# A change to a kernel

A Trainium2 kernel in raw Bass. Each change is traced through the code before it is run; then its result is given, and at the end why.

## The inputs

From the reference program:

~~~python
D_MODEL = 1024
BATCH = 1
SEQ = 256
DEPTH = 2
GROUP_WIDTH = D_MODEL // 2
D_MIX = 3 * GROUP_WIDTH
ATTN_HEADS = 4
ATTN_HEAD_DIM = GROUP_WIDTH // (2 * ATTN_HEADS)
Q_BLOCK = 128
SSD_HEAD_DIM = 64
SSD_HEADS = GROUP_WIDTH // SSD_HEAD_DIM
SSD_GROUPS = 2
SSD_STATE = 128
SSD_CONV = 4
SSD_CHUNK = 128
SSD_XBC = GROUP_WIDTH + 2 * SSD_GROUPS * SSD_STATE
SC_WIDTH = GROUP_WIDTH
SC_CONV = 3
D_FF = 2816
N_EXPERTS = 8
TOP_K = 2
D_FF_EXPERT = 3584
MOE_BLOCK = 256
EPS = 1e-6
QK_WIDTH = ATTN_HEADS * 2 * ATTN_HEAD_DIM
IN_WIDTHS = (QK_WIDTH, QK_WIDTH, ATTN_HEADS * 2 * ATTN_HEAD_DIM,
             GROUP_WIDTH, SSD_XBC, SSD_HEADS,
             SC_WIDTH, SC_WIDTH, SC_WIDTH)
IN_COLS = sum(IN_WIDTHS)
IN_SPLITS = tuple(int(v) for v in np.cumsum(IN_WIDTHS)[:-1])
kernel_name = 'hymba_style_diffattn_ssd_shortconv_moe'
~~~

The reference program's inputs, by name, type and shape:

~~~text
x: float32 [1, 256, 1024]
c: float32 [1, 1024]
w_mod: float32 [2, 1024, 6144]
b_mod: float32 [2, 6144]
norm_mix_pre: float32 [2, 1024]
norm_mix_post: float32 [2, 1024]
norm_ffn_pre: float32 [2, 1024]
norm_ffn_post: float32 [2, 1024]
w_in: float32 [2, 1024, 4616]
w_out: float32 [2, 1536, 1024]
lambda_qk: float32 [2, 4, 64]
attn_subln: float32 [2, 128]
ssd_conv_w: float32 [2, 4, 1024]
ssd_conv_b: float32 [2, 1024]
ssd_dt_bias: float32 [2, 8]
ssd_a_log: float32 [2, 8]
ssd_d: float32 [2, 8]
ssd_norm: float32 [2, 512]
sconv_w: float32 [2, 3, 512]
ffn_w1: float32 [1, 1024, 2816]
ffn_w3: float32 [1, 1024, 2816]
ffn_w2: float32 [1, 2816, 1024]
moe_router: float32 [1, 1024, 8]
moe_w1: float32 [1, 8, 1024, 3584]
moe_w3: float32 [1, 8, 1024, 3584]
moe_w2: float32 [1, 8, 3584, 1024]
~~~

## The kernel

This version passes the check below. Parts that the changes do not touch are left out, as marked.

~~~python
import math
from contextlib import ExitStack
import concourse.bass as bass
from concourse import mybir
ALU = mybir.AluOpType
ACT = mybir.ActivationFunctionType
AX = mybir.AxisListType
F32 = mybir.dt.float32
F32R = mybir.dt.float32r
I32 = mybir.dt.int32
U32 = mybir.dt.uint32
P = 128
EPS = 1e-6
NEG = -1e30
D = 1024
SEQ = 256
DEPTH = 2
GW = D // 2
HEADS = 4
HD = GW // (2 * HEADS)
SH, SP_, SG, SN = 8, 64, 2, 128
XBC = GW + 2 * SG * SN
SCONV, CCONV = 3, 4
FF = 2816
NE = 8
FE = 3584
KT = D // P
TT = SEQ // P
NM = 6 * KT
OFF = dict(q=0, k=GW, v=2 * GW, z=3 * GW, xbc=4 * GW, dt=4 * GW + XBC)
OFF["gb"] = OFF["dt"] + SH
OFF["gc"] = OFF["gb"] + GW
OFF["u"] = OFF["gc"] + GW
SLOT = 2048
RING = 7
STAGES = 3
JSTAGES = 6
LEAD = 3
FCH = 512
NCH = FE // FCH
JOB_SLOTS = NCH * 6
EXTRA = 3
NJOB = NE + EXTRA
NQ = FF // 256
NMOD = NM // 2
FIRST_MOD = 2 * KT // 2
OUTS = [("xbc", 0), ("xbc", 1), ("xbc", 2), ("xbc", 3), ("q", 0), ("q", 1), ("k", 0), ("k", 1),
        ("v", 0), ("v", 1), ("gc", 0), ("gc", 1), ("u", 0), ("u", 1), ("gb", 0), ("gb", 1),
        ("z", 0), ("z", 1)]
NOUT = len(OUTS)
TOKEN_MAJOR = ("v", "z")
WOUT_ORDER = [4, 5, 2, 3, 0, 1]
NU = HEADS * TT
AFTER_OUT = {
    0: [("dt", 0), ("conv", 0)], 1: [("conv", 1)], 2: [("conv", 2)], 3: [("conv", 3), ("cum", 0)],
    5: [("tok", 0)], 7: [("decay", 0)],
    9: [("ssd", 0), ("soft", 0)],
    10: [("decay", 1), ("soft", 1), ("pt", 0)],
    11: [("pv", 0), ("soft", 2), ("pt", 1)],
    12: [("ssd", 1), ("pv", 1), ("soft", 3), ("pt", 2)],
    13: [("pv", 2), ("soft", 4), ("pt", 3)],
    14: [("pv", 3), ("soft", 5), ("pt", 4)],
    15: [("sconv", 0), ("pv", 4), ("soft", 6), ("pt", 5)],
    16: [("pv", 5), ("soft", 7), ("pt", 6)],
    17: [("pv", 6), ("ssdnorm", 0), ("pt", 7)],
}
def schedule():
    s = []
    staged = [DEPTH * (NOUT + len(WOUT_ORDER)) + 3 * NQ]
    def split(l=0):
        if staged[0]:
            staged[0] -= 1
            s.append(("split", l, 0))
    def mods(l, a, b):
        for i in range(a, b):
            s.append(("mod", l, i))
            s.append(("modcol", l, i))
    mods(0, 0, FIRST_MOD)
    s.append(("modfin", 0, 0))
    for _ in range(LEAD):
        split()
    next_mod = 0
    for l in range(DEPTH):
        s.append(("norm", l, 0))
        m = FIRST_MOD if l == 0 else next_mod
        first = m
        for i in range(NOUT):
            s.append(("out", l, i))
            split(l)
            if first < m <= NMOD:
                s.append(("modcol", l, m - 1))
            if m < NMOD:
                s.append(("mod", l, m))
            m += 1
            s.extend((name, l, j) for name, j in AFTER_OUT.get(i, []))
        s.append(("modfin", l, 1))
        for n in range(len(WOUT_ORDER)):
            if n == 1:
                s.append(("pv", l, 7))
                s.append(("ssdT", l, 0))
            if n == 3:
                s.append(("attn", l, 0))
            if n == 4:
                s.append(("grow", l, 0))
            s.append(("wout", l, n))
            split(l)
        s.append(("post", l, 0))
        s.append(("norm", l, 1))
        s.append(("grow", l, 1))
        if l == 0:
            for q in range(NQ + 1):
                if q < NQ:
                    s.append(("up", l, q))
                    split(l)
                    s.append(("gate", l, q))
                    split(l)
                if q:
                    s.append(("down", l, q - 1))
                    split(l)
                if q:
                    mods(1, next_mod, next_mod + 2)
                    next_mod += 2
                    if next_mod == FIRST_MOD:
                        s.append(("modfin", 1, 0))
            s.append(("post", l, 1))
    return s
RMS = ["pre_mix", "ssd", "attn", "post_mix", "pre_ffn", "post_ffn"]
RMS_OF = dict(pre_mix=D, ssd=GW // SG, attn=2 * HD, post_mix=D, pre_ffn=D, post_ffn=D)
def lam_init(layer):
    return 0.8 - 0.6 * math.exp(-0.3 * layer)
def build(nc, x, c, w_mod, b_mod, norm_mix_pre, norm_mix_post, norm_ffn_pre, norm_ffn_post,
          w_in, w_out, lambda_qk, attn_subln, ssd_conv_w, ssd_conv_b, ssd_dt_bias,
          ssd_a_log, ssd_d, ssd_norm, sconv_w, ffn_w1, ffn_w3, ffn_w2,
          moe_router, moe_w1, moe_w3, moe_w2, out):
    def k_rows(w, k0, nk, col, n):
        return w.rearrange("(t p) n -> p t n", p=P)[:, k0:k0 + nk, col:col + n]
    def out_slot(l, i):
        kind, half = OUTS[i]
        if kind in TOKEN_MAJOR:
            return k_rows(w_in[l], half * 4, 4, OFF[kind], 512)
        return k_rows(w_in[l], 0, KT, OFF[kind] + 256 * half, 256)
    SCHED = schedule()
    of_step = {"out": out_slot,
               "wout": lambda l, n: k_rows(w_out[l], 2 * WOUT_ORDER[n], 2, 0, D),
               "up": lambda l, q: k_rows(ffn_w1[0], 0, KT, q * 256, 256),
               "gate": lambda l, q: k_rows(ffn_w3[0], 0, KT, q * 256, 256),
               "down": lambda l, q: k_rows(ffn_w2[0], 2 * q, 2, 0, D)}
    staged_src = [of_step[name](l, i) for name, l, i in SCHED if name in of_step]
    ND = len(staged_src)
    stream = []
    n_mod = n_st = 0
    for name, l, i in SCHED:
        if name == "mod":
            stream.append((True, n_mod, k_rows(w_mod[l], 0, KT, i * 256, 256)))
            n_mod += 1
        elif name == "split":
            stream.append((False, n_st, staged_src[n_st]))
            n_st += 1
    NS = len(stream)
    stream_of = [n for n, (is_mod, _, _) in enumerate(stream) if not is_mod]
    stream_of_mod = [n for n, (is_mod, _, _) in enumerate(stream) if is_mod]
    assert n_st == ND and not any(m for m, _, _ in stream[-RING:])
    JOB = []
    for _ch in range(NCH + 1):
        if _ch < NCH:
            JOB += [("w1", _ch, 0), ("w1", _ch, 1), ("w3", _ch, 0), ("w3", _ch, 1)]
        if _ch:
            JOB += [("w2", _ch - 1, 0), ("w2", _ch - 1, 1)]
    assert len(JOB) == JOB_SLOTS and JOB_SLOTS % RING == 0 and JOB_SLOTS % JSTAGES == 0
    w1_v = moe_w1[0].rearrange("e (t p) n -> e p t n", p=P)
    w3_v = moe_w3[0].rearrange("e (t p) n -> e p t n", p=P)
    w2_v = moe_w2[0].rearrange("e (t p) n -> e p t n", p=P)
    def job_source(e, kind, ch, half):
        if kind == "w2":
            return w2_v[bass.ds(e, 1), :, ch * 4 + half * 2:ch * 4 + half * 2 + 2, :].rearrange("e p t n -> (e p) t n")
        v = w1_v if kind == "w1" else w3_v
        return v[bass.ds(e, 1), :, half * 4:half * 4 + 4, ch * FCH:(ch + 1) * FCH].rearrange("e p t n -> (e p) t n")
    with ExitStack() as ctx:
        def sb(name, shape, dt=F32, stack=ctx):
            return stack.enter_context(nc.sbuf_tensor(name, shape, dt))
        def sem(name):
            return ctx.enter_context(nc.semaphore(name))
        with ExitStack() as loading:
            ring = sb("weight_ring", [P, RING, SLOT], F32, loading)
        ring_lo = sb("lo_ring", [P, RING, SLOT], F32R)
        st_hi = [sb(f"stage_hi{i}", [P, SLOT], F32R) for i in range(STAGES)]
        x_tok = sb("x_tok", [P, TT, D])
        xn = sb("xn", [P, TT, D])
        h_hi = sb("h_hi", [P, KT, SEQ], F32R)
        h_lo = sb("h_lo", [P, KT, SEQ], F32R)
        qk = sb("qk", [P, KT, SEQ])
        praw = sb("praw", [P, 3, P])
        pcol = sb("pcol", [P, 3 * P])
        gate_row = sb("gate_row", [P, D])
        modc = sb("modc", [P, DEPTH, NM])
        acol = sb("acol", [P, DEPTH, 2, KT])
        gcol = sb("gcol", [P, DEPTH, 2, KT])
        subc = sb("subc", [P, DEPTH])
        macc = sb("macc", [P, 2, 256])
        c_act = sb("c_act", [P, KT])
        ident = sb("ident", [P, P])
        ones = sb("ones", [P, P])
        upper = sb("upper", [P, P])
        strict = sb("strict", [P, P])
        maskT = sb("maskT", [P, P])
        maskq = sb("maskq", [P, 2, P])
        iota = sb("iota", [P, P])
        neghalf = sb("neghalf", [P, 8])
        small = sb("small", [P, 3, DEPTH * SH])
        lamq = sb("lamq", [P, DEPTH, 4, HD])
        lamp = sb("lamp", [P, DEPTH, 2, HD])
        lams = sb("lams", [P, DEPTH, 2])
        lame = sb("lame", [P, DEPTH, 2])
        nlam = sb("nlam", [P, DEPTH])
        aexp = sb("aexp", [P, DEPTH * SH])
        wdt = sb("wdt", [P, DEPTH, KT, SH])
        wrt = sb("wrt", [P, KT, NE])
        sumsq = sb("sumsq", [P, DEPTH * len(RMS), 8])
        msq = sb("msq", [P, DEPTH * len(RMS), 8])
        rstd = sb("rstd", [P, DEPTH * len(RMS), 8])
        lix = sb("lix", [P, TT, NE], U32)
        ejob = sb("ejob", [P, NJOB], I32)
# ... lines 223 to 226 left out
        PADX = CCONV - 1
        PADU = SCONV - 1
# ... lines 229 to 272 left out
        a_hi = m("a_hi", [P, 4, P], F32R)
        a_lo = m("a_lo", [P, 4, P], F32R)
        y_e = m("y_e", [P, D])
        sel = m("sel", [P, TT, P], F32R)
        selg = m("selg", [P, TT, P])
        selgT = m("selgT", [P, TT, P])
        lg, lmx, oh1, oh2, msk, gts = (m(n, [P, TT, NE]) for n in ("lg", "lmx", "oh1", "oh2", "msk", "gts"))
        lixf = m("lixf", [P, TT, 2])
        ldel, led, lden, lg1, lg2 = (m(n, [P, TT]) for n in ("ldel", "led", "lden", "lg1", "lg2"))
        posj, mskj, gtsj = (m(n, [P, TT, NJOB + 1]) for n in ("posj", "mskj", "gtsj"))
        cnts, over, ranki, rank = (m(n, [P, NE]) for n in ("cnts", "over", "ranki", "rank"))
        ohk = m("ohk", [P, EXTRA, NE])
        pick = m("pick", [P, TT, EXTRA, NE])
        epick = m("epick", [P, EXTRA, NE])
        ejobf = m("ejobf", [P, NJOB])
        njf = m("njf", [P, 1])
        ht_hi = h_hi[:].rearrange("p k s -> p (k s)").rearrange("p (t d) -> p t d", t=TT)
        ht_lo = h_lo[:].rearrange("p k s -> p (k s)").rearrange("p (t d) -> p t d", t=TT)
        ps = ctx.enter_context(nc.psum_tensor("ps", [P, 8, 512], F32))
        def pair(b):
            return ps[:, b:b + 2, :].rearrange("p b n -> p (b n)")
        def mod_bank(l, i):
            return 3 if l and i < FIRST_MOD else 2
        SSDB = 3
        DTC, ACC, ALC, CBC = 0, 16, 32, 256
        UPB, GATEB, TPB, YB = 0, 1, 2, 4
        FREE = [3, 6, 7, 3]
        landed = [sem(f"weights_landed{i}") for i in range(RING)]
        hi_ready = sem("hi_ready")
        lo_ready = sem("lo_ready")
        st_used = sem("st_used")
        macc_ready = sem("macc_ready")
        mcol_done = sem("mcol_done")
        x_landed = sem("x_landed")
        par_landed = sem("par_landed")
        consts = sem("consts")
        zeroed = sem("zeroed")
        parT = sem("parT")
        pars = sem("pars")
        c_ready = sem("c_ready")
        lam_s = sem("lam_s")
        lam_e = sem("lam_e")
        mod_ready = sem("mod_ready")
        grow_done = sem("grow_done")
        grow_ready = sem("grow_ready")
        ss_ready = sem("ss_ready")
        rstd_ready = sem("rstd_ready")
        xn_ready = sem("xn_ready")
        xnT_ready = sem("xnT_ready")
        hT_ready = sem("hT_ready")
        hh_ready = sem("hh_ready")
        hl_ready = sem("hl_ready")
        proj_done = sem("proj_done")
# ... lines 326 to 398 left out
        def rq(l, name):
            return l * len(RMS) + RMS.index(name)
        def col(tile, row):
            return pcol[:, tile * P + row:tile * P + row + 1]
        def cols(tile, row, n):
            return pcol[:, tile * P + row:tile * P + row + n]
        ROW_BMOD = 8
        GAIN = {"pre_mix": 0, "post_mix": 16, "pre_ffn": 32, "post_ffn": 48}
        ROW_CW = 64
        ROW_CB, ROW_SW, ROW_SN, ROW_AS = 0, 16, 40, 48
        DT_BIAS, A_LOG, D_SKIP = range(3)
        NOUT_Z = OUTS.index(("z", 1)) + 1
        NOUT_V = OUTS.index(("v", 1)) + 1
        NOUT_GB = OUTS.index(("gb", 1)) + 1
        @block.sync
        def _(sp):
            sp.dma_start(x_tok[:], x.rearrange("b (t p) d -> p (b t) d", p=P)).then_inc(x_landed, 16)
            for n, (_, _, src) in enumerate(stream):
                if n >= RING:
                    was_mod, i, _ = stream[n - RING]
                    sp.wait_ge(macc_ready if was_mod else st_used, i + 1)
                sp.dma_start(ring[:, n % RING, :].rearrange("p (a b) -> p a b", a=src.shape[1]),
                             src).then_inc(landed[n % RING], 16)
            def load_expert(job, e):
                for i, (kind, ch, half) in enumerate(JOB):
                    s = (NS + i) % RING
                    sp.wait_ge(st_used, job * JOB_SLOTS + (ND + i - RING + 1))
                    src = job_source(e, kind, ch, half)
                    sp.dma_start(ring[:, s, :].rearrange("p (a b) -> p a b", a=src.shape[1]),
                                 src).then_inc(landed[s], 16)
# ... lines 429 to 438 left out
            sp.wait_ge(stored, 16)
        @block.gpsimd
        def _(pool):
            nc.gpsimd.memset(ones[:], 1.0)
            nc.gpsimd.memset(neghalf[:], -0.5)
            nc.gpsimd.memset(maskq[:], 0.0)
            nc.gpsimd.memset(maskT[:], 0.0)
            nc.gpsimd.memset(ident[:], 0.0)
            nc.gpsimd.drain()
            nc.gpsimd.affine_select(out=ident[:], in_=ident[:], compare_op=ALU.not_equal, fill=1.0,
                                    base=0, pattern=[[-1, P]], channel_multiplier=1)
            nc.gpsimd.affine_select(out=upper[:], in_=ones[:], compare_op=ALU.is_ge, fill=0.0,
                                    base=0, pattern=[[1, P]], channel_multiplier=-1)
            nc.gpsimd.affine_select(out=strict[:], in_=ones[:], compare_op=ALU.is_gt, fill=0.0,
                                    base=0, pattern=[[1, P]], channel_multiplier=-1)
            nc.gpsimd.affine_select(out=maskT[:], in_=maskT[:], compare_op=ALU.is_ge, fill=NEG,
                                    base=0, pattern=[[1, P]], channel_multiplier=-1)
            nc.gpsimd.affine_select(out=maskq[:, 1, :], in_=maskq[:, 1, :], compare_op=ALU.is_ge, fill=NEG,
                                    base=0, pattern=[[-1, P]], channel_multiplier=1)
            nc.gpsimd.iota(iota[:], pattern=[[1, P]], base=0, channel_multiplier=0,
                           allow_small_or_imprecise_dtypes=True)
            nc.gpsimd.drain().then_inc(consts, 1)
            def serve_rms(l, name, n):
                r = rq(l, name)
                pool.wait_ge(ss_ready, r + 1)
                nc.gpsimd.tensor_scalar(msq[:, r, 0:n], sumsq[:, r, 0:n], 1.0 / RMS_OF[name], EPS, ALU.mult, ALU.add)
                nc.gpsimd.drain()
                nc.gpsimd.tensor_tensor(rstd[:, r, 0:n], msq[:, r, 0:n], neghalf[:, 0:n],
                                        ALU.pow).then_inc(rstd_ready, 1)
            for name, l, i in SCHED:
                if name == "norm":
                    serve_rms(l, ("pre_mix", "pre_ffn")[i], TT)
                elif name == "ssdnorm":
                    serve_rms(l, "ssd", TT * SG)
                elif name == "attn":
                    serve_rms(l, "attn", TT * HEADS)
                elif name == "post":
                    serve_rms(l, ("post_mix", "post_ffn")[i], TT)
                elif name == "sconv":
                    pool.wait_ge(proj_out, NOUT * l + NOUT_GB)
                    nc.gpsimd.memset(uT[:, :, 0:PADU], 0.0)
                    nc.gpsimd.tensor_tensor(uT[:, :, PADU:], uT[:, :, PADU:], gcT[:], ALU.mult)
                    nc.gpsimd.drain()
                    for j in range(4):
                        nc.gpsimd.tensor_scalar(gcT[:, j, :], uT[:, j, 0:SEQ],
                                                col(2, ROW_SW + 12 * l + j), None, ALU.mult)
                    for k in range(1, SCONV):
                        for j in range(4):
                            nc.gpsimd.tensor_scalar(s_tap, uT[:, j, k:k + SEQ],
                                                    col(2, ROW_SW + 12 * l + 4 * k + j), None, ALU.mult)
                            nc.gpsimd.drain()
                            nc.gpsimd.tensor_tensor(gcT[:, j, :], gcT[:, j, :], s_tap, ALU.add)
                            nc.gpsimd.drain()
                    nc.gpsimd.tensor_tensor(gbT[:], gcT[:], gbT[:], ALU.mult)
                    nc.gpsimd.drain().then_inc(sconv_ready, 1)
            serve_rms(DEPTH - 1, "post_ffn", TT)
        @block.scalar
        def _(act):
# ... lines 497 to 514 left out
            for l in range(DEPTH):
                act.dma_start(wdt[:, l], k_rows(w_in[l], 0, KT, OFF["dt"], SH)).then_inc(par_landed, 16)
            act.dma_start(wrt[:], k_rows(moe_router[0], 0, KT, 0, NE)).then_inc(par_landed, 16)
            act.wait_ge(pars, 1)
            nc.scalar.activation(c_act[:], cols(0, 0, KT), ACT.Silu).then_inc(c_ready, 1)
            nc.scalar.activation(aexp[:], small[:, A_LOG, :], ACT.Exp)
            act.wait_ge(lam_s, 1)
            nc.scalar.activation(lame[:], lams[:], ACT.Exp).then_inc(lam_e, 1)
            def squares(l, name, parts, scratch):
                r = rq(l, name)
                for i, a in enumerate(parts):
                    if i and i % len(scratch) == 0:
                        nc.scalar.drain()
                    nc.scalar.activation(scratch[i % len(scratch)], a, ACT.Square, accum_out=sumsq[:, r, i:i + 1])
                nc.scalar.drain().then_inc(ss_ready, 1)
            xn_scratch = [xn[:, t, :] for t in range(TT)]
            def copy_projection(l, i):
                kind, half = OUTS[i]
                if kind in TOKEN_MAJOR and not half:
                    return
                act.wait_ge(proj_done, NOUT * l + i + 1)
                if kind == "v":
# ... lines 537 to 546 left out
            for name, l, i in SCHED:
                if name == "split":
                    n, k = stream_of[n_split], n_split
                    act.wait_ge(landed[n % RING], 16 * (n // RING + 1))
                    if k >= STAGES:
                        act.wait_ge(st_used, k - STAGES + 1)
                    nc.scalar.copy(st_hi[k % STAGES][:], ring[:, n % RING, :]).then_inc(hi_ready, 1)
                    n_split += 1
                elif name == "norm":
# ... lines 556 to 648 left out
            nc.scalar.activation(led[:], ldel[:], ACT.Exp).then_inc(r_exp, 1)
            nc.scalar.mul(selgT[:], maskq[:, 0:1, :].to_broadcast([P, TT, P]), 0.0).then_inc(sgt_ready, 1)
            def gathered_hi(job):
                for g in range(2):
                    act.wait_ge(gat_done, job * 4 + (g + 1))
                    nc.scalar.copy(xe_hi[:, 4 * g:4 * g + 4, :],
                                   ps[:, FREE[g], :].rearrange("p (k n) -> p k n", k=4)).then_inc(xh_ready, 1)
# ... lines 656 to 659 left out
            with act.Fori(0, n_jobs) as job:
                def split(i):
                    n = NS + i
                    act.wait_ge(landed[n % RING], job * (16 * JOB_SLOTS // RING) + 16 * (n // RING + 1))
                    act.wait_ge(st_used, job * JOB_SLOTS + (ND + i - JSTAGES + 1))
                    nc.scalar.copy(jst_hi[i % JSTAGES][:], ring[:, n % RING, :]).then_inc(hi_ready, 1)
                def silu(ch):
                    act.wait_ge(m_up, job * NCH + (ch + 1))
                    if ch:
                        act.wait_ge(m_ac, job * NCH + ch)
                    nc.scalar.activation(m_silu[:], ps[:, UPB, :], ACT.Silu).then_inc(m_sl, 1)
                def transposed(ch):
                    act.wait_ge(m_tp, job * NCH + (ch + 1))
                    nc.scalar.copy(a_hi[:], ps[:, TPB, :].rearrange("p (k n) -> p k n", k=4)).then_inc(m_th, 1)
# ... lines 674 to 701 left out
        def _(dve):
# ... lines 703 to 715 left out
            nc.vector.drain()
            dve.wait_ge(c_ready, 1)
            def per_head(a):
                return a.unsqueeze(2).to_broadcast([P, SH, SP_])
            def heads(a):
                return a.rearrange("p (h n) -> p h n", h=SH)
            def raw(a):
                return a.bitcast(F32)
            def norm(l, s):
                n = 2 * l + s
                r = rq(l, ("pre_mix", "pre_ffn")[s])
# ... lines 727 to 730 left out
                for g in range(5):
                    if g < 4:
                        dve.wait_ge(xnT_ready, 4 * n + g + 1)
                        for j in range(2):
                            kt = 2 * g + j
                            nc.vector.tensor_scalar(hT[:, kt, :], ps[:, 4 + g % 2, j * SEQ:(j + 1) * SEQ],
                                                    acol[:, l, s, kt:kt + 1], modc[:, l, 3 * KT * s + kt:3 * KT * s + kt + 1],
                                                    ALU.mult, ALU.add)
                        nc.vector.drain().then_inc(hT_ready, 1)
# ... lines 740 to 743 left out
            def post_norm(l, s, name, parts):
                r = rq(l, name)
                dve.wait_ge(rstd_ready, r + 1)
                dve.wait_ge(grow_ready, 2 * l + s + 1)
                for t in range(TT):
                    nc.vector.scalar_tensor_tensor(out=xn[:, t, :], in0=parts[t], scalar=rstd[:, r, t:t + 1],
                                                   in1=gate_row[:], op0=ALU.mult, op1=ALU.mult)
                nc.vector.drain()
                nc.vector.tensor_tensor(x_tok[:], x_tok[:], xn[:], ALU.add)
                nc.vector.drain().then_inc(x_ready, 1)
            n_split = n_macc = 0
            for name, l, i in SCHED:
                if name == "split":
                    n, k = stream_of[n_split], n_split
                    dve.wait_ge(hi_ready, k + 1)
                    if k >= STAGES:
                        dve.wait_ge(st_used, k - STAGES + 1)
                    nc.vector.tensor_tensor(ring_lo[:, n % RING, :], ring[:, n % RING, :], raw(st_hi[k % STAGES][:]),
                                            ALU.subtract).then_inc(lo_ready, 1)
                    n_split += 1
                elif name == "mod":
                    n = stream_of_mod[n_macc]
                    dve.wait_ge(landed[n % RING], 16 * (n // RING + 1))
                    if n_macc >= 2:
                        dve.wait_ge(mcol_done, n_macc - 1)
                    w = ring[:, n % RING, :].rearrange("p (k n) -> p k n", k=KT)
                    acc = macc[:, n_macc % 2, :]
                    for k in range(KT):
                        if k:
                            nc.vector.drain()
                            nc.vector.scalar_tensor_tensor(out=acc, in0=w[:, k, :], scalar=c_act[:, k:k + 1], in1=acc,
                                                           op0=ALU.mult, op1=ALU.add)
                        else:
                            nc.vector.tensor_scalar(acc, w[:, k, :], c_act[:, k:k + 1], None, ALU.mult)
                    nc.vector.drain().then_inc(macc_ready, 1)
                    n_macc += 1
                elif name == "modfin":
                    a, b = (0, 2 * KT) if i == 0 else (2 * KT, NM)
                    dve.wait_ge(mcol_done, NMOD * l + b // 2)
                    nc.vector.tensor_tensor(modc[:, l, a:b], ps[:, mod_bank(l, a // 2), a:b],
                                            cols(0, ROW_BMOD + NM * l + a, b - a), ALU.add)
                    nc.vector.drain()
                    for s, (pre, post) in enumerate((("pre_mix", "post_mix"), ("pre_ffn", "post_ffn"))):
                        o = 3 * KT * s
                        if s == i:
                            nc.vector.scalar_tensor_tensor(out=acol[:, l, s], in0=modc[:, l, o + KT:o + 2 * KT], scalar=1.0,
                                                           in1=cols(1, GAIN[pre] + KT * l, KT), op0=ALU.add, op1=ALU.mult)
                        if i:
                            nc.vector.tensor_tensor(gcol[:, l, s], modc[:, l, o + 2 * KT:o + 3 * KT],
                                                    cols(1, GAIN[post] + KT * l, KT), ALU.mult)
                    nc.vector.drain().then_inc(mod_ready, 1)
                elif name == "norm":
                    norm(l, i)
                elif name == "conv":
                    dve.wait_ge(proj_out, NOUT * l + i + 1)
                    if i == 0:
                        nc.vector.memset(xbcT[:, :, 0:PADX], 0.0)
                        nc.vector.drain()
                    if 4 * l + i > 0:
                        dve.wait_ge(conv_done, 4 * l + i)
                    for k in range(CCONV):
                        for j in range(2):
                            ct = 2 * i + j
                            w = col(1, ROW_CW + 8 * CCONV * l + 8 * k + ct)
                            if k == 0:
                                nc.vector.tensor_scalar(cacc[:, j, :], xbcT[:, ct, 0:SEQ], w,
                                                        col(2, ROW_CB + 8 * l + ct), ALU.mult, ALU.add)
                            else:
                                nc.vector.scalar_tensor_tensor(out=cacc[:, j, :], in0=xbcT[:, ct, k:k + SEQ], scalar=w,
                                                               in1=cacc[:, j, :], op0=ALU.mult, op1=ALU.add)
                        last = nc.vector.drain()
                    last.then_inc(conv_acc, 1)
                elif name == "dt":
                    dve.wait_ge(dt_mm, l + 1)
                    bias = small[:, DT_BIAS, SH * l:SH * (l + 1)].unsqueeze(1).to_broadcast([P, TT, SH])
                    nc.vector.tensor_tensor(dtr[:], ps[:, SSDB, DTC:DTC + TT * SH].rearrange("p (t h) -> p t h", t=TT),
                                            bias, ALU.add)
# ... lines 821 to 843 left out
                    nc.vector.drain()
                    an = aexp[:, SH * l:SH * (l + 1)].unsqueeze(1).to_broadcast([P, TT, SH])
                    nc.vector.scalar_tensor_tensor(out=dA[:], in0=dtr[:], scalar=-1.0, in1=an, op0=ALU.mult, op1=ALU.mult)
                    nc.vector.drain().then_inc(dt_ready, 1)
# ... lines 848 to 1036 left out
            def select(job, table_job):
                for t in range(TT):
                    one = lambda a: a[:, t, bass.ds(table_job, 1)]
                    nc.vector.tensor_scalar(sel[:, t, :], iota[:], one(posj), one(mskj), ALU.is_equal, ALU.mult)
                    nc.vector.tensor_scalar(selg[:, t, :], iota[:], one(posj), one(gtsj), ALU.is_equal, ALU.mult)
                nc.vector.drain().then_inc(sel_ready, 1)
            def gathered_lo(job):
                for g in range(2):
                    dve.wait_ge(gat_done, job * 4 + (g + 3))
                    nc.vector.tensor_copy(xe_lo[:, 4 * g:4 * g + 4, :],
                                          ps[:, FREE[2 + g], :].rearrange("p (k n) -> p k n", k=4)).then_inc(xl_ready, 1)
            def scattered(job):
                for g in range(4):
                    t, half = g // 2, g % 2
                    dve.wait_ge(sca_done, job * 4 + (g + 1))
                    y = y_moe[:, t, half * 512:(half + 1) * 512]
                    nc.vector.tensor_tensor(y, y, ps[:, FREE[g], :], ALU.add).then_inc(sca_out, 1)
            select(0, 0)
            gathered_lo(0)
            with dve.Fori(0, n_jobs) as job:
                def split(i):
                    n = NS + i
                    dve.wait_ge(hi_ready, job * JOB_SLOTS + (ND + i + 1))
                    nc.vector.tensor_tensor(ring_lo[:, n % RING, :], ring[:, n % RING, :], raw(jst_hi[i % JSTAGES][:]),
                                            ALU.subtract).then_inc(lo_ready, 1)
                def product(ch):
                    dve.wait_ge(m_sl, job * NCH + (ch + 1))
                    dve.wait_ge(m_gt, job * NCH + (ch + 1))
                    nc.vector.tensor_tensor(m_act[:, ch % 2, :], m_silu[:], ps[:, GATEB, :], ALU.mult).then_inc(m_ac, 1)
                def transposed(ch):
                    dve.wait_ge(m_th, job * NCH + (ch + 1))
                    nc.vector.tensor_tensor(a_lo[:], ps[:, TPB, :].rearrange("p (k n) -> p k n", k=4), raw(a_hi[:]),
                                            ALU.subtract).then_inc(m_tl, 1)
                for i in range(4):
                    split(i)
                for ch in range(1, NCH + 1):
                    o = 4 if ch == 1 else 6 * ch - 2
                    split(o)
                    product(ch - 1)
# ... lines 1076 to 1078 left out
                    if ch < NCH:
# ... lines 1080 to 1086 left out
                        split(o + 5)
                    else:
                        transposed(ch - 1)
                        gathered_lo(job + 1)
# ... lines 1091 to 1094 left out
        def _(pe):
            used = [0]
            def weights(l, name, i):
                k = used[0]
                used[0] += 1
                pe.wait_ge(lo_ready, k + 1)
                a = staged_src[k].shape[1]
                return [s.rearrange("p (a b) -> p a b", a=a)
                        for s in (st_hi[k % STAGES][:], ring_lo[:, stream_of[k] % RING, :])]
            mm = nc.tensor.matmul
            def product(dst, left, right, start, stop):
                (lh, ll), (rh, rl) = left, right
                mm(dst, lh, rh, start=start, stop=False)
                mm(dst, lh, rl, start=False, stop=False)
                return mm(dst, ll, rh, start=False, stop=stop)
            pe.wait_ge(par_landed, 18 * 16)
            pe.wait_ge(consts, 1)
            pe.wait_ge(zeroed, 1)
            for i in range(3):
                last = nc.tensor.transpose(ps[:, 7, i * P:(i + 1) * P], praw[:, i, :], ident[:])
            last.then_inc(parT, 1)
            def mix_parts(tile, t):
                s = slice(t * P, (t + 1) * P)
                if tile >= 8:
                    return sc_hi[:, tile - 8, s], sc_lo[:, tile - 8, s]
                return h_hi[:, tile, s], h_lo[:, tile, s]
            n_mcol = 0
            for name, l, i in SCHED:
                if name == "modcol":
                    b = mod_bank(l, i)
                    if i == 0 and l:
                        pe.wait_ge(x_ready, 2 * l - 1)
                    if i == FIRST_MOD:
                        pe.wait_ge(mod_ready, 2 * l + 1)
                    pe.wait_ge(macc_ready, n_mcol + 1)
                    for j in range(2):
                        last = mm(ps[:, b, 2 * i + j:2 * i + j + 1], macc[:, n_mcol % 2, j * P:(j + 1) * P], ones[:, 0:1],
                                  start=True, stop=True)
                    last.then_inc(mcol_done, 1)
                    n_mcol += 1
                elif name == "norm":
                    n = 2 * l + i
                    pe.wait_ge(xn_ready, n + 1)
                    for g in range(4):
                        if g >= 2:
                            pe.wait_ge(hT_ready, 4 * n + g - 1)
                        for j in range(2):
                            for t in range(TT):
                                kt = 2 * g + j
                                last = nc.tensor.transpose(ps[:, 4 + g % 2, j * SEQ + t * P:j * SEQ + (t + 1) * P],
                                                           xn[:, t, kt * P:(kt + 1) * P], ident[:])
                        last.then_inc(xnT_ready, 1)
                    pe.wait_ge(hl_ready, 4 * n + 4)
                elif name == "out":
                    kind, half = OUTS[i]
                    n = NOUT * l + i
                    if kind in TOKEN_MAJOR:
                        if half == 0 and n:
                            pe.wait_ge(proj_out, n)
                        wh, wl = weights(l, name, i)
                        for t in range(TT):
                            for k in range(4):
                                kt = 4 * half + k
                                s = slice(t * P, (t + 1) * P)
                                last = product(ps[:, t, :], (h_hi[:, kt, s], h_lo[:, kt, s]), (wh[:, k, :], wl[:, k, :]),
                                               kt == 0, kt == KT - 1)
                        last.then_inc(st_used, 1)
                        if half:
                            nc.tensor.drain().then_inc(proj_done, 2)
                    else:
                        if n >= 2:
                            pe.wait_ge(proj_out, n - 1)
# ... lines 1167 to 1174 left out
                elif name == "dt":
                    for t in range(TT):
                        for k in range(KT):
                            last = mm(ps[:, SSDB, DTC + SH * t:DTC + SH * (t + 1)], hT[:, k, t * P:(t + 1) * P], wdt[:, l, k, :],
                                      start=(k == 0), stop=(k == KT - 1))
                    last.then_inc(dt_mm, 1)
                elif name == "cum":
                    pe.wait_ge(dt_ready, l + 1)
                    for t in range(TT):
                        mm(ps[:, SSDB, ACC + SH * t:ACC + SH * (t + 1)], upper[:], dA[:, t, :], start=True, stop=True)
                    mm(ps[:, SSDB, ALC:ALC + SH], ones[:], dA[:, 0, :], start=True, stop=True).then_inc(cum_done, 1)
                elif name == "tok":
                    pe.wait_ge(conv_done, 4 * l + 4)
# ... lines 1188 to 1194 left out
                elif name == "decay":
                    if i == 0:
                        pe.wait_ge(tok_act, l + 1)
                    else:
                        pe.wait_ge(y_out, 2 * l + 1)
                        pe.wait_ge(state_ready, l + 1)
                    for h in range(SH):
                        mm(pair(4)[:, h * P:(h + 1) * P], dA[:, i, h:h + 1].to_broadcast([P, P]), upper[:],
                           start=True, stop=True)
                    for g in range(SG):
# ... lines 1205 to 1260 left out
                elif name == "grow":
                    if i == 0:
                        pe.wait_ge(mod_ready, 2 * l + 2)
                        pe.wait_ge(mixf_ready, 2 * l + 1)
                    else:
# ... lines 1266 to 1270 left out
                elif name == "wout":
                    r = WOUT_ORDER[i]
                    if i == 0:
                        pe.wait_ge(proj_out, NOUT * (l + 1))
                        pe.wait_ge(mod_ready, 2 * l + 2)
                        pe.wait_ge(mt_ready, 2 * l + 2)
                    if i % 2 == 0:
# ... lines 1278 to 1288 left out
                elif name in ("up", "gate"):
# ... lines 1290 to 1292 left out
                    if i:
                        pe.wait_ge(f_ac if b else f_sl, i)
                    wh, wl = weights(l, name, i)
                    for j in range(2):
# ... lines 1297 to 1300 left out
                    last.then_inc(st_used, 1)
                    nc.tensor.drain().then_inc(f_gt if b else f_up, 1)
                elif name == "down":
                    wh, wl = weights(l, name, i)
# ... lines 1305 to 1320 left out
            for g in range(4):
# ... lines 1322 to 1327 left out
                if g == 1:
# ... lines 1329 to 1332 left out
                    mm(ps[:, 6, 32:40], ones[:], msk[:, 0, :], start=True, stop=False)
                    mm(ps[:, 6, 32:40], ones[:], msk[:, 1, :], start=False, stop=True).then_inc(pos_done, 1)
            pe.wait_ge(htok_l, 4)
            for half in range(2):
                last = mm(ps[:, YB + half, :], maskq[:, 0, :], y_moe[:, 0, 0:512], start=True, stop=True)
            last.then_inc(m_dn, 1)
            def gather(job):
                pe.wait_ge(sel_ready, job + 1)
                for g in range(4):
                    if g == 3:
                        pe.wait_ge(xh_ready, job * 2 + 1)
                    src = (ht_hi, ht_lo)[g // 2]
                    for k in range(4):
                        kt = 4 * (g % 2) + k
                        for t in range(TT):
                            last = mm(ps[:, FREE[g], k * P:(k + 1) * P], src[:, t, kt * P:(kt + 1) * P], sel[:, t, :],
                                      start=(t == 0), stop=(t == TT - 1))
                    last.then_inc(gat_done, 1)
            def scatter(job):
                pe.wait_ge(ye_out, job + 1)
                pe.wait_ge(sgt_ready, job + 1)
                for g in range(4):
                    t, half = g // 2, g % 2
                    if g == 3:
                        pe.wait_ge(sca_out, job * 4 + 1)
                    mm(ps[:, FREE[g], :], selgT[:, t, :], y_e[:, half * 512:(half + 1) * 512],
                       start=True, stop=True).then_inc(sca_done, 1)
            pe.wait_ge(routed, 1)
            n_jobs = pe.value_load(njob[0:1, 0:1], min_val=NE, max_val=NJOB)
            gather(0)
            with pe.Fori(0, n_jobs) as job:
                slot = [0]
                def job_weights(kind):
                    i = slot[0]
                    assert JOB[i][0] == kind
                    pe.wait_ge(lo_ready, job * JOB_SLOTS + (ND + i + 1))
                    slot[0] += 1
                    a = 2 if kind == "w2" else 4
                    return [s.rearrange("p (a b) -> p a b", a=a)
                            for s in (jst_hi[i % JSTAGES][:], ring_lo[:, (NS + i) % RING, :])]
                def transpose(ch):
                    pe.wait_ge(m_ac, job * NCH + (ch + 1))
                    for k in range(4):
                        last = nc.tensor.transpose(ps[:, TPB, k * P:(k + 1) * P], m_act[:, ch % 2, k * P:(k + 1) * P], ident[:])
                    last.then_inc(m_tp, 1)
                pe.wait_ge(xh_ready, job * 2 + 2)
                pe.wait_ge(xl_ready, job * 2 + 2)
                for ch in range(NCH + 1):
                    if ch < NCH:
                        for b, kind in ((UPB, "w1"), (GATEB, "w3")):
                            if ch:
                                pe.wait_ge(m_sl if b == UPB else m_ac, job * NCH + ch)
                            for kh in range(2):
                                wh, wl = job_weights(kind)
# ... lines 1387 to 1390 left out
                                last.then_inc(st_used, 1)
                            nc.tensor.drain().then_inc(m_up if b == UPB else m_gt, 1)
                            if ch and b == UPB:
                                transpose(ch - 1)
# ... lines 1395 to 1421 left out
_INS = ["x", "c", "w_mod", "b_mod", "norm_mix_pre", "norm_mix_post", "norm_ffn_pre", "norm_ffn_post",
# ... lines 1423 to 1425 left out
_OUTS = [((1, SEQ, D), "float32")]
def kernel(**inputs):
# ... lines 1428 to 1433 left out
    for name in _INS:
        a = _np.ascontiguousarray(inputs[name])
        arrays[f"in_{name}_dram"] = a
        args.append(nc.dram_tensor(f"in_{name}_dram", a.shape, _mybir.dt.from_np(a.dtype), kind="ExternalInput").ap())
    for i, (shape, dtype) in enumerate(_OUTS):
        dt = _mybir.dt.from_np(_np.dtype(dtype))
        args.append(nc.dram_tensor(f"out_{i}_dram", shape, dt, kind="ExternalOutput").ap())
# ... lines 1441 to 1444 left out
~~~

## The check

Each version is built for the chip and then run in the instruction-level simulator with its race detector on. The run must end, and the outputs must be finite and agree with the reference within bounds. A version can fail by a data race, a semaphore race, a deadlock, NaN or inf, wrong values, a read of memory that it has not written, or a refusal by the build. The simulator fills memory that was never written with NaN and refuses most reads of bytes that still belong to an earlier tile. The race detector takes semaphore waits and drains, with what follows from them, as order. Queue order serves between TensorE's matmuls and transposes, except in the row-tile case below; on another engine it does not order a compute instruction's write after an earlier compute instruction's read, whatever the distance. It also counts as data races, when nothing orders them, two engines on one PSUM bank and 32-partition quadrant, reads included; two matmuls from different row tiles of one tiling mode into one bank and quadrant; and two Pool instructions in which different Q7 cores both read or both write the same 16 partitions, the cores being counted from each operand's start partition. A wait on an engine's compute instruction covers its earlier compute instructions. Most reads of SBUF or PSUM bytes last written under another tensor's name are refused, padding included.

## Change 1, to the kernel above

~~~diff
--- before.py
+++ after.py
@@ -32,7 +32,7 @@
 OFF["gc"] = OFF["gb"] + GW
 OFF["u"] = OFF["gc"] + GW
 SLOT = 2048
-RING = 7
+RING = 6
 STAGES = 3
 JSTAGES = 6
 LEAD = 3
@@ -75,25 +75,29 @@
         for i in range(a, b):
             s.append(("mod", l, i))
             s.append(("modcol", l, i))
+    waiting = []
+    def finish_pmod():
+        while waiting:
+            s.append(("modcol",) + waiting.pop(0))
+    def pmod(l, i):
+        finish_pmod()
+        s.append(("pmod", l, i))
+        waiting.append((l, i))
     mods(0, 0, FIRST_MOD)
     s.append(("modfin", 0, 0))
     for _ in range(LEAD):
         split()
-    next_mod = 0
     for l in range(DEPTH):
         s.append(("norm", l, 0))
-        m = FIRST_MOD if l == 0 else next_mod
-        first = m
         for i in range(NOUT):
             s.append(("out", l, i))
             split(l)
-            if first < m <= NMOD:
-                s.append(("modcol", l, m - 1))
-            if m < NMOD:
-                s.append(("mod", l, m))
-            m += 1
+            if l == 0 and FIRST_MOD + i < NMOD:
+                pmod(l, FIRST_MOD + i)
             s.extend((name, l, j) for name, j in AFTER_OUT.get(i, []))
-        s.append(("modfin", l, 1))
+        if l == 0:
+            finish_pmod()
+            s.append(("modfin", 0, 1))
         for n in range(len(WOUT_ORDER)):
             if n == 1:
                 s.append(("pv", l, 7))
@@ -112,16 +116,18 @@
                 if q < NQ:
                     s.append(("up", l, q))
                     split(l)
+                    pmod(1, 2 * q)
                     s.append(("gate", l, q))
                     split(l)
+                    pmod(1, 2 * q + 1)
                 if q:
                     s.append(("down", l, q - 1))
                     split(l)
-                if q:
-                    mods(1, next_mod, next_mod + 2)
-                    next_mod += 2
-                    if next_mod == FIRST_MOD:
-                        s.append(("modfin", 1, 0))
+            pmod(1, NMOD - 2)
+            pmod(1, NMOD - 1)
+            finish_pmod()
+            s.append(("modfin", 1, 0))
+            s.append(("modfin", 1, 1))
             s.append(("post", l, 1))
     return s
 RMS = ["pre_mix", "ssd", "attn", "post_mix", "pre_ffn", "post_ffn"]
@@ -196,6 +202,7 @@
         acol = sb("acol", [P, DEPTH, 2, KT])
         gcol = sb("gcol", [P, DEPTH, 2, KT])
         subc = sb("subc", [P, DEPTH])
+        pm = sb("pool_mod", [P, 2, KT // 2, 256])
         macc = sb("macc", [P, 2, 256])
         c_act = sb("c_act", [P, KT])
         ident = sb("ident", [P, P])
@@ -291,6 +298,8 @@
         ps = ctx.enter_context(nc.psum_tensor("ps", [P, 8, 512], F32))
         def pair(b):
             return ps[:, b:b + 2, :].rearrange("p b n -> p (b n)")
+        def mod_units(n):
+            return n if n <= FIRST_MOD else 2 * n - FIRST_MOD
         def mod_bank(l, i):
             return 3 if l and i < FIRST_MOD else 2
         SSDB = 3
@@ -301,6 +310,8 @@
         hi_ready = sem("hi_ready")
         lo_ready = sem("lo_ready")
         st_used = sem("st_used")
+        pm_landed = [sem(f"pool_mod_landed{i}") for i in range(2)]
+        pacc_ready = sem("pacc_ready")
         macc_ready = sem("macc_ready")
         mcol_done = sem("mcol_done")
         x_landed = sem("x_landed")
@@ -465,8 +476,33 @@
                 nc.gpsimd.drain()
                 nc.gpsimd.tensor_tensor(rstd[:, r, 0:n], msq[:, r, 0:n], neghalf[:, 0:n],
                                         ALU.pow).then_inc(rstd_ready, 1)
+            halves = [(l, i, half) for name, l, i in SCHED if name == "pmod" for half in range(2)]
+            def load_half(n):
+                if n < len(halves):
+                    l, i, half = halves[n]
+                    pool.dma_start(pm[:, n % 2], k_rows(w_mod[l], half * KT // 2, KT // 2, i * 256, 256)
+                                   ).then_inc(pm_landed[n % 2], 16)
+            load_half(0)
+            load_half(1)
+            pool.wait_ge(c_ready, 1)
+            n_half = 0
             for name, l, i in SCHED:
-                if name == "norm":
+                if name == "pmod":
+                    for half in range(2):
+                        n = n_half
+                        w = pm[:, n % 2]
+                        pool.wait_ge(pm_landed[n % 2], 16 * (n // 2 + 1))
+                        cb = c_act[:, half * 4:half * 4 + 4].unsqueeze(2).to_broadcast([P, KT // 2, 256])
+                        nc.gpsimd.tensor_tensor(w, w, cb, ALU.mult)
+                        nc.gpsimd.drain()
+                        nc.gpsimd.tensor_tensor(w[:, 0:2, :], w[:, 0:2, :], w[:, 2:4, :], ALU.add)
+                        nc.gpsimd.drain()
+                        pool.wait_ge(mcol_done, FIRST_MOD + n - 1)
+                        nc.gpsimd.tensor_tensor(macc[:, (FIRST_MOD + n) % 2, :], w[:, 0, :], w[:, 1, :], ALU.add)
+                        nc.gpsimd.drain().then_inc(pacc_ready, 1)
+                        load_half(n + 2)
+                        n_half += 1
+                elif name == "norm":
                     serve_rms(l, ("pre_mix", "pre_ffn")[i], TT)
                 elif name == "ssdnorm":
                     serve_rms(l, "ssd", TT * SG)
@@ -779,10 +815,14 @@
                     n_macc += 1
                 elif name == "modfin":
                     a, b = (0, 2 * KT) if i == 0 else (2 * KT, NM)
-                    dve.wait_ge(mcol_done, NMOD * l + b // 2)
-                    nc.vector.tensor_tensor(modc[:, l, a:b], ps[:, mod_bank(l, a // 2), a:b],
+                    dve.wait_ge(mcol_done, mod_units(NMOD * l + b // 2))
+                    bank = ps[:, mod_bank(l, a // 2), :]
+                    nc.vector.tensor_tensor(modc[:, l, a:b], bank[:, a:b],
                                             cols(0, ROW_BMOD + NM * l + a, b - a), ALU.add)
                     nc.vector.drain()
+                    if l or i:
+                        nc.vector.tensor_tensor(modc[:, l, a:b], modc[:, l, a:b], bank[:, NM + a:NM + b], ALU.add)
+                        nc.vector.drain()
                     for s, (pre, post) in enumerate((("pre_mix", "post_mix"), ("pre_ffn", "post_ffn"))):
                         o = 3 * KT * s
                         if s == i:
@@ -1124,14 +1164,19 @@
                     b = mod_bank(l, i)
                     if i == 0 and l:
                         pe.wait_ge(x_ready, 2 * l - 1)
-                    if i == FIRST_MOD:
-                        pe.wait_ge(mod_ready, 2 * l + 1)
-                    pe.wait_ge(macc_ready, n_mcol + 1)
-                    for j in range(2):
-                        last = mm(ps[:, b, 2 * i + j:2 * i + j + 1], macc[:, n_mcol % 2, j * P:(j + 1) * P], ones[:, 0:1],
-                                  start=True, stop=True)
-                    last.then_inc(mcol_done, 1)
-                    n_mcol += 1
+                    if i == FIRST_MOD and l == 0:
+                        pe.wait_ge(mod_ready, 1)
+                    units = mod_units(NMOD * l + i + 1) - mod_units(NMOD * l + i)
+                    for u in range(units):
+                        if units == 1:
+                            pe.wait_ge(macc_ready, n_mcol + 1)
+                        else:
+                            pe.wait_ge(pacc_ready, n_mcol - FIRST_MOD + 1)
+                        for j in range(2):
+                            last = mm(ps[:, b, u * NM + 2 * i + j:u * NM + 2 * i + j + 1],
+                                      macc[:, n_mcol % 2, j * P:(j + 1) * P], ones[:, 0:1], start=True, stop=True)
+                        last.then_inc(mcol_done, 1)
+                        n_mcol += 1
                 elif name == "norm":
                     n = 2 * l + i
                     pe.wait_ge(xn_ready, n + 1)
~~~

### Trace

1. Hunks in order.
- `RING` 7→6: `weight_ring`, `ring_lo`, the `landed` list and every `% RING` index.
- `schedule`: new `pmod` steps. Each `pmod`'s `modcol` waits in `waiting` until the next `pmod` or a closing `finish_pmod()`. Layer 1's mods all move into layer 0's FFN, and both layer 1 `modfin` steps go after the last `down`.
- `pool_mod`, [P, 2, 4, 256] fp32, is new.
- `mod_units` is new; semaphores `pm_landed[2]` and `pacc_ready` are new.
- Pool: DMA loads, products, a write into `macc`.
- DVE `modfin`: new wait count, and a second addend from columns `NM+a:NM+b`.
- PE `modcol`: two units per mod, columns `u*NM+2i+j`, and a narrower `mod_ready` wait.

2. Space. A `SLOT` row is 2048×4 = 8192 bytes. The stack `loading` closes right after `weight_ring`, so `ring_lo` can reuse its bytes, and the saving is one slot, 8192 bytes. `pool_mod` takes 2×4×256×4 = 8192 bytes. The net growth is zero. The overlays in lines 229 to 272 are left out.

3. Ring counts. `JOB_SLOTS` = 7×6 = 42, and 42 % 6 = 0, so the assert holds. `mod` steps remain only for layer 0, i = 0..7. ND = 2×24+33 = 81 and NS = 89. The last six stream entries are splits. SP at n=6 waits `macc_ready` ≥ 1, which frees slot 0. At n=14 the old entry is n=8, split 0, so it waits `st_used` ≥ 1. Expert item i=0 uses slot 89 % 6 = 5, whose old entry is n=83, split 75. The wait is ND−6+1 = 76, exactly its use. Slot 5 has had 14 loads (5, 11, ..., 83), and ACT waits 16×(89//6+1) = 240 = 16×15. Each job adds 7 loads, 112. These counts agree.

4. Can DVE overwrite `ring_lo` early with one slot fewer? In a job DVE waits only `hi_ready`. ACT's copy of item i waited `st_used` ≥ ND+i−5, so item i−6, the slot's former user, is finished. SP's load waits for the same value. In the dense part `st_used` ≥ k−2 is stronger. Does this add a deadlock? `JSTAGES` already forced distance six on ACT, so SP's wait asks nothing further. Closed.

5. Mod counts. `pmod` in layer 0: i=8..23, 16 of them. Layer 1: q=0..10 gives 0..21, then 22 and 23. That is 40 mods, 80 halves. `mod_units(48)` = 88 = 8+80. `modfin` waits are 8, `mod_units(24)`=40, `mod_units(32)`=56 and 88. `finish_pmod()` precedes each layer's late `modfin`, so the last modcol is queued before it. `mod_ready` still counts 1 to 4 in the same order.

6. `macc` reuse. Half n writes `macc[:, (8+n)%2]` after `mcol_done` ≥ 7+n. Half 0: slot 0 was last read by unit 6, finished at count 7. Half 1: unit 7, count 8. Half 2: unit 8, count 9. Last, n=79: slot 1, unit 85, count 86. The DVE's own writes of slots 0 and 1 were awaited by PE through `macc_ready`, so Pool's wait orders them too. PE reads half n after `pacc_ready` ≥ n_mcol−8+1, that is 1 for unit 8 and 80 for unit 87. The increment sits on a drain.

7. Does Pool wait on something that needs Pool? Half 2 belongs to the second `pmod`; its need, unit 8, is in the `modcol` that `finish_pmod` appended just before it. Half 3 needs count 10, the second unit of that same modcol, which needs only half 1. The printed Pool waits point to the same or earlier schedule steps. The first `c_ready` wait comes after Pool's `consts` drain, which PE's `parT` needs. No cycle appears.

8. `pool_mod` buffers. Halves 0 and 1 are loaded first; half n waits `pm_landed[n%2]` ≥ 16(n//2+1), and half 79 waits for 640, 40 loads. Load n+2 is issued after the sum and its drain, so the DMA overwrites no pending read. One DMA per semaphore is in flight, which satisfies the Trainium skill's DMA page. A load has 128×4 = 512 runs of 1 KiB without a cast. Every element is written under `pool_mod` before its read. Product, pair sum and final sum are separated by drains, and all operands start at partition 0, so no Q7 core crosses another's partitions. Operands are in SBUF, which matters because GpSimd cannot touch PSUM.

9. Values. Half 0 uses k tiles 0..3 with `c_act` 0..3; half 1 uses 4..7. The sum w0+w2 and w1+w3, then both, is the full half. The two units land in columns 2i+j and 48+2i+j. Layer 1, i=7 writes bank 3 columns 14, 15, 62, 63; i=23 writes bank 2 columns 46, 47, 94, 95. `modfin(0,1)` reads 16:48 and 64:96. `modfin(1,0)` reads 0:16 and 48:64. Layer 0's first half has one unit, and `if l or i` skips the addend there. Each `tensor_tensor` has one PSUM input and is drained before the next.

10. PSUM banks: may PE write bank 2 or 3 during a DVE read? (0,8) writes bank 2 and waits `mod_ready` ≥ 1, past `modfin(0,0)`. For l=1 the wait ≥ 3 is gone. The last `modfin` to read bank 2 before layer 1's modcols is `modfin(0,1)`, and `wout` i=0 already waits `mod_ready` ≥ 2. `modfin(1,0)` reads bank 3 at count 56, after which modcols write only bank 2. `modfin(1,1)` reads bank 2 at 88, the end. Layer 1's `dt` enters bank 3 after `norm`, whose `hT_ready` follows DVE's modfin drains.

11. `modcol(1,0)` now follows gate 0, ahead of the `f_sl` wait at up 1. If `grow(0,1)` used bank 3, ACT's evacuation could still be open. Its bank is in lines 1266 to 1270, and up's opening waits in 1290 to 1292; both are left out. `x_ready` ≥ 1 covers the post-norm reads. Bank 3's results must also survive until the last down. The down targets are left out as well, though bank 2 already held mods through this part and bank 3 carried them for a while. The printed lines show no fault.

12. Accumulation: each modcol matmul has `start=True, stop=True`. The Trainium skill's PSUM page says `first_mm` clears bits, not data, across the bank. Earlier columns therefore keep their data, and no open group is visible in bank 2 or 3 beside them.

13. Forecast: no certain fault is found. The riskiest new access is Pool's `macc` write, closed by `pool.wait_ge(mcol_done, FIRST_MOD + n - 1)`. The remaining risk is the earlier, longer occupation of bank 3 against unprinted FFN and grow lines, which would show as a data race. A pass is the forecast.

Verdict before the run: it passes the check (chance of passing: 79 in 100).

### Result

The version passed the check.

## Why change 1 passed

A near version deadlocked:

~~~text
DeadlockException: Deadlock detected!
simulate(): machine quiescent with 7 timeline(s) still parked — deadlock:
  Core 0: DVE waits for ACT, ACT waits for PE, PE waits for DVE.
  The program has branches, so an instruction said to be still to come may never run.
  Core 0: DVE is stuck at I-3408 (EventSemaphore, just before kernel.py:797): hi_ready (Sem106) is 40 and must be >= 41. ACT I-2045 (TensorCopy, kernel.py:589) would add 1, but ACT is stuck at it; 82 more instructions would add to it.
[cut]
~~~

From that version to this one:

~~~diff
--- before.py
+++ after.py
@@ -1165,6 +1165,6 @@
                     if i == 0 and l:
                         pe.wait_ge(x_ready, 2 * l - 1)
-                    if i == FIRST_MOD:
-                        pe.wait_ge(mod_ready, 2 * l + 1)
+                    if i == FIRST_MOD and l == 0:
+                        pe.wait_ge(mod_ready, 1)
                     units = mod_units(NMOD * l + i + 1) - mod_units(NMOD * l + i)
                     for u in range(units):
~~~

The riskiest place is PE's bank guard before `modcol(1, 8)`. The change moves layer 1's `modfin` steps behind the last `down`, so `mod_ready` reaches 3 only after all of layer 0's FFN splits on DVE. The near version kept `if i == FIRST_MOD:` with `pe.wait_ge(mod_ready, 2 * l + 1)`.

In that version `modcol(1, 8)` follows gate 4, when PE has consumed 24+2+9+2 = 37 staged weights. ACT's split 40 needs `st_used` ≥ 40−3+1 = 38. DVE waits for that copy with `hi_ready` ≥ 41 while the count is 40, exactly the printed stall. DVE therefore never reaches `modfin(1, 0)`. The printed part of the message does not show PE's instruction, only that PE waits for DVE; the two versions differ in this wait alone.

`if i == FIRST_MOD and l == 0:` removes that demand. The ordering stays sound. Layer 1 modcols from i=8 write bank 2, while `modfin(1, 0)` reads bank 3. Bank 2's earlier `modfin` reader, `modfin(0, 1)`, is covered by `pe.wait_ge(mod_ready, 2 * l + 2)` at layer 0's first `wout`, and the post-norm reads by `pe.wait_ge(x_ready, 2 * l - 1)` before `modcol(1, 0)`. The deciding rule comes from code and message: a wait must not need an increment that its own engine's later work holds back.

On a chip. No chip run of this version is shown, and a pass in the simulator leaves that open.

The trace in hindsight. The forecast was right. Step 10 addressed it: it showed that removing the layer 1 wait leaves bank 2 ordered after `modfin(0,1)`; `x_ready` ≥ 1, named in step 11, covers the post-norm reads. Steps 5 to 7 recount correctly to 80 halves, 88 units and waits with no cycle. It did not trace why the old wait would deadlock, which a removed wait did not require. Step 11 rested on left-out lines for the grow, up and down banks; the pass settles its bank 3 race doubt for the simulator only. Step 2 left the overlays unseen, and the build settles that space doubt.

To carry over. When a schedule change moves a signalling step such as `modfin` later, recompute each wait on its semaphore against the staged-buffer counts, and check that any wait dropped for this is still covered by an earlier one on the same bank.
